# A change to a kernel

A Trainium2 kernel in Tile. Each change is traced through the code before it is run; then its result is given, and at the end why.

## The inputs

From the reference program:

~~~python
D_MODEL = 1024
BATCH = 1
SEQ = 1024
DEPTH = 1
CHUNK = 64
EPS = 1e-6
D_MIX = D_MODEL
CONV_K = 4
SSD_HEADS = 8
SSD_HEAD_DIM = 64
SSD_DIM = SSD_HEADS * SSD_HEAD_DIM
SSD_GROUPS = 2
SSD_STATE = 128
SSD_CONV_DIM = SSD_DIM + 2 * SSD_GROUPS * SSD_STATE
ATT_HEADS = 4
ATT_KV_HEADS = 2
ATT_HEAD_DIM = 64
ATT_DIM = ATT_HEADS * ATT_HEAD_DIM
ATT_KV_DIM = ATT_KV_HEADS * ATT_HEAD_DIM
WINDOW = 128
WIN_CHUNKS = WINDOW // CHUNK
GDN_HEADS = 4
GDN_HEAD_K = 64
GDN_HEAD_V = 64
GDN_KDIM = GDN_HEADS * GDN_HEAD_K
GDN_DIM = GDN_HEADS * GDN_HEAD_V
GDN_CONV_DIM = 2 * GDN_KDIM + GDN_DIM
FF = ((8 * D_MODEL // 3 + 255) // 256) * 256
IN_SIZES = (ATT_DIM, ATT_KV_DIM, ATT_KV_DIM,
            SSD_DIM, SSD_CONV_DIM, SSD_HEADS,
            GDN_CONV_DIM, GDN_DIM, GDN_HEADS, GDN_HEADS)
IN_COLS = sum(IN_SIZES)
kernel_name = "hybrid_ssd_swa_gdn_sandwich_block"
_drawn_inputs = setup_inputs
def setup_inputs(seed: int = 0) -> dict:
    key = jax.random.key(seed)
    ks = jax.random.split(key, 24)
    L = DEPTH
    def nrm(k, shape, scale):
        return jax.random.normal(k, shape, jnp.float32) * scale
    def gain(k, shape):
        return 1.0 + 0.05 * jax.random.normal(k, shape, jnp.float32)
    def dt_bias_init(k, shape):
        u = jax.random.uniform(k, shape, jnp.float32, math.log(1e-3), math.log(1e-1))
        dtv = jnp.exp(u)
        return dtv + jnp.log(-jnp.expm1(-dtv))
    def a_log_init(k, shape):
        return jnp.log(jax.random.uniform(k, shape, jnp.float32, 1.0, 16.0))
    return {
        "x": nrm(ks[0], (BATCH, SEQ, D_MODEL), 1.0),
        "pre_mix_norm": gain(ks[1], (L, D_MODEL)),
        "post_mix_norm": gain(ks[2], (L, D_MODEL)),
        "pre_ffn_norm": gain(ks[3], (L, D_MODEL)),
        "post_ffn_norm": gain(ks[4], (L, D_MODEL)),
        "w_in": nrm(ks[5], (L, D_MODEL, IN_COLS), D_MODEL ** -0.5),
        "w_out": nrm(ks[6], (L, D_MIX, D_MODEL), D_MIX ** -0.5),
        "attn_sinks": nrm(ks[7], (L, ATT_HEADS), 0.5),
        "ssd_conv_w": nrm(ks[8], (L, CONV_K, SSD_CONV_DIM), CONV_K ** -0.5),
        "ssd_conv_b": nrm(ks[9], (L, SSD_CONV_DIM), 0.01),
        "ssd_dt_bias": dt_bias_init(ks[10], (L, SSD_HEADS)),
        "ssd_A_log": a_log_init(ks[11], (L, SSD_HEADS)),
        "ssd_D": 1.0 + 0.1 * jax.random.normal(ks[12], (L, SSD_HEADS), jnp.float32),
        "ssd_norm_w": gain(ks[13], (L, SSD_DIM)),
        "gdn_conv_w": nrm(ks[14], (L, CONV_K, GDN_CONV_DIM), CONV_K ** -0.5),
        "gdn_dt_bias": dt_bias_init(ks[15], (L, GDN_HEADS)),
        "gdn_A_log": a_log_init(ks[16], (L, GDN_HEADS)),
        "gdn_norm_w": gain(ks[17], (L, GDN_HEAD_V)),
        "ffn_w_gate": nrm(ks[18], (L, D_MODEL, FF), D_MODEL ** -0.5),
        "ffn_w_up": nrm(ks[19], (L, D_MODEL, FF), D_MODEL ** -0.5),
        "ffn_w_down": nrm(ks[20], (L, FF, D_MODEL), FF ** -0.5),
    }
def setup_inputs(seed=0):
    import zlib
    import numpy as np
    out = dict(_drawn_inputs(seed))
    spreads = {}
    factors = {'attn_sinks': 64.0,
     'ssd_conv_b': 5.464,
     'gdn_dt_bias': 34.68,
     'gdn_norm_w': 3.663,
     'gdn_A_log': 8.0}
    for name, (base, spread) in spreads.items():
        noise = np.random.default_rng([zlib.crc32(name.encode()), seed]).standard_normal(out[name].shape)
        drawn = base * np.exp(spread * noise) if base else spread * noise
        out[name] = __import__('jax').numpy.asarray(drawn.astype(out[name].dtype))
    for name, factor in factors.items():
        out[name] = (out[name] * factor).astype(out[name].dtype)
    return out
~~~

## The kernel

This version passes the check below. Parts that the changes do not touch are left out, as marked.

~~~python
import math
from contextlib import ExitStack
import numpy as np
import concourse.bass as bass
import concourse.tile as tile
from concourse import mybir
F32 = mybir.dt.float32
F32R = mybir.dt.float32r
AF = mybir.ActivationFunctionType
ALU = mybir.AluOpType
PSUM = bass.MemoryType.PSUM
DRAM = bass.MemoryType.DRAM
AX = mybir.AxisListType.X
P = 128
SEQ = 1024
D = 1024
KB = D // P
HT = 512
NT = HT // P
FF = 2816
NF = FF // P
EPS = 1e-6
NEG = -1e30
GT = 4
ACTS = 17
KQS = 2
SB = 2
WC = 544
# ... lines 29 to 40 stand in the diff
O_AQ, O_AK, O_AV, O_Z, O_X, O_DT, O_G, O_GZ, O_GB, O_GA = (
    0, 256, 384, 512, 1024, 2048, 2056, 2824, 3080, 3084)
INS = ["x", "pre_mix_norm", "post_mix_norm", "pre_ffn_norm", "post_ffn_norm", "w_in", "w_out",
       "attn_sinks", "ssd_conv_w", "ssd_conv_b", "ssd_dt_bias", "ssd_A_log", "ssd_D", "ssd_norm_w",
       "gdn_conv_w", "gdn_dt_bias", "gdn_A_log", "gdn_norm_w", "ffn_w_gate", "ffn_w_up",
# ... lines 46 to 62 left out
def trunk(ctx, tc, a):
    nc = tc.nc
    dma = nc.sync.dma_start
    act = nc.scalar.activation
    vec, pool, pe = nc.vector, nc.gpsimd, nc.tensor
    stt = vec.scalar_tensor_tensor
# ... lines 69 to 81 stand in the diff
    ps_at = ph1.enter_context(tc.tile_pool(name="ps_at", bufs=2, space=PSUM))
# ... lines 83 to 88 stand in the diff
    with tc.high_priority():
        dma(cst[:, 0:128], a["consts"][:, 0:128])
    ident, upper, ones, neg_dist = cst[:, 0:128], cst[:, 128:256], cst[:, 256:384], cst[:, 384:640]
    mhalf = perm.tile([P, 8], F32, name="mhalf")
    pool.memset(mhalf, -0.5)
# ... lines 94 to 106 left out
    def load_rest():
        dma(cst[:, 128:], a["consts"][:, 128:640])
        tmp = cpool.tile([P, HT + 3], F32, tag="cb", name="ctmp")
        dma(tmp[:, 0:140], a["consts"][:, 640:780])
        act(out=ident_r, in_=ident, func=AF.Copy)
        act(out=mask_r, in_=tmp[:, 0:128], func=AF.Copy)
        act(out=sel_r, in_=tmp[0:24, 128:140], func=AF.Copy)
# ... lines 114 to 131 left out
        for nm, b0, c0 in (("gdn", 8, 0), ("gdn", 11, 384), ("ssd", 0, 0), ("ssd", 4, 512)):
            n = 3 if nm == "gdn" else 4
            cw = cpool.tile([P, HT + 3], F32, tag="cb", name=f"cw_{nm}{c0}")
            if nm == "gdn":
                pool.memset(cw[0:5, 0:n * P], 0.0)
            dma(cw[0:4, 0:n * P], a[f"{nm}_conv_w"][0][:, c0:c0 + n * P])
            if nm == "ssd":
                dma(cw[4:5, 0:n * P], a["ssd_conv_b"][:, c0:c0 + n * P])
# ... lines 140 to 142 left out
        act(out=wconv.rearrange("p b k -> p (b k)"), in_=pt[:, 0:70], func=AF.Copy, scale=0.5)
    def bc(ap, n):
        return ap[:, :, None].to_broadcast([ap.shape[0], ap.shape[1], n])
    def rsq(v, n, stream="mm"):
        r = small.tile([P, 8], F32, tag=f"rsq_{stream}", name="rsq")
        pool.tensor_tensor(r[:, 0:n], v, mhalf[:, 0:n], op=ALU.pow)
        return r[:, 0:n]
    def split_eng():
        cnt[0] += 1
        return pool if phase[0] == 1 and cnt[0] % 2 else vec
    def split_piece(name, n, width, hi, lo, fill):
        def v(t):
            return t[:, 0:n * width].rearrange("p (k c) -> p k c", k=n)
        with tc.high_priority():
            raw = wpool.tile([P, WC], F32, tag="wr", name=f"wr_{name}")
            for dst, src in fill:
                dma(v(raw)[:, :, dst:dst + src.shape[1]], src.rearrange("(k p) c -> p k c", p=P))
            act(out=v(hi), in_=v(raw), func=AF.Copy)
# ... lines 161 to 168 stand in the diff
        for k0 in range(0, kb, n0):
            n = min(n0, kb - k0)
            nm = f"{name}{k0}"
            out += split_piece(nm, n, width, *(tiles or wpair)(nm),
                               [(dst, src[k0 * P:(k0 + n) * P]) for dst, src in srcs])
        return out
    def gemm_rows(ps, hl, wp, tsl):
        for k, ((hi, lo), (whi, wlo)) in enumerate(zip(hl, wp)):
            pe.matmul(ps, hi[:, tsl], whi, start=k == 0, stop=False)
            pe.matmul(ps, hi[:, tsl], wlo, start=False, stop=False)
            pe.matmul(ps, lo[:, tsl], whi, start=False, stop=k == len(wp) - 1)
    def gemm(ps, wp, hl):
        for k, ((whi, wlo), (hi, lo)) in enumerate(zip(wp, hl)):
            pe.matmul(ps, whi, hi, start=k == 0, stop=False)
            pe.matmul(ps, whi, lo, start=False, stop=False)
            pe.matmul(ps, wlo, hi, start=False, stop=k == len(wp) - 1)
    def split_alloc(name, hp):
        return [(hp.tile([P, HT], F32R, tag="hhi", name=f"hhi_{name}{k}", bufs=KB),
                 hp.tile([P, HT], F32R, tag="hlo", name=f"hlo_{name}{k}", bufs=KB))
                for k in range(KB)]
    def split_T(name, nats, t0, out, wcols, streams=("mm",)):
        n = len(nats)
        s = slice(t0 * P, (t0 + n) * P)
        for i, k0 in enumerate(range(0, KB, NT // n)):
# ... lines 193 to 197 left out
            for e in range(NT // n):
# ... lines 199 to 201 left out
                act(out=out[k][0][:, s], in_=q, func=AF.Copy, scale=w)
                stt(out=out[k][1][:, s], in0=q, scalar=w, in1=f32(out[k][0][:, s]),
                    op0=ALU.mult, op1=ALU.subtract)
    def cols_of(xt):
        return lambda k: xt[:, k * P:(k + 1) * P]
    def halves_of(o):
        return lambda k: o[k // 4][:, k % 4 * P:(k % 4 + 1) * P]
    def pair_of(xt):
        return [xt[:, 0:HT], xt[:, HT:D]]
    def rms_scale(t_nat):
        ss = small.tile([P, 2], F32, tag="ss", name="ss")
        for g in range(2):
            junk = jpool[0].tile([P, 512], mybir.dt.bfloat16, tag=jpool[1], name="junk", bufs=1)
            act(out=junk, in_=t_nat[:, g * 512:(g + 1) * 512], func=AF.Square,
                accum_out=ss[:, g:g + 1])
        return mean_rsq(ss, "mm")
    def mean_rsq(ss, name):
        v = small.tile([P, 1], F32, tag="ssv", name="ssv")
        vec.tensor_reduce(v, ss, axis=AX, op=ALU.add)
        vec.tensor_scalar(v, v, 1.0 / D, EPS, op0=ALU.mult, op1=ALU.add)
        return rsq(v, 1)
    w_in = a["w_in"][0]
    x_in = a["x"][0]
# ... lines 225 to 231 stand in the diff
    stp = ph1.enter_context(tc.tile_pool(name="stp", bufs=1))
    cpool = ph1.enter_context(tc.tile_pool(name="cpool", bufs=2))
    jpool[:] = [cpool, "junk"]
    carry = stp.tile([P, 14, 3], F32, name="carry")
    S_bd = stp.tile([P, 2, P], F32, name="S_bd")
# ... lines 237 to 239 left out
    def load_norm(h):
        def load(t):
            xt = npool.tile([P, D], F32, tag="nat", name=f"x_{h}{t}")
            r0 = h * HT + t * P
            dma(xt, x_in[r0:r0 + P])
            return xt
        xts = []
        with tc.high_priority():
            for t in range(NT):
                if h == 0 and t == 2:
                    break
                xts.append(load(t))
                if h == 0 and t == 0:
                    dma(nw8[:, 0:P], a["pre_mix_norm"][0].rearrange("(k p) -> k p", p=P))
        for t in range(len(xts), NT):
            xts.append(load(t))
        hT = split_alloc(f"a{h}", hpool)
# ... lines 257 to 259 left out
        for step in STEPS if h == 0 else (NT,):
            nats = []
            for xt in xts[t0:t0 + step]:
                r = rms_scale(xt)
                for g in range(2):
                    s = slice(g * HT, (g + 1) * HT)
                    vec.tensor_scalar(xt[:, s], xt[:, s], r, None, op0=ALU.mult)
                nats.append(cols_of(xt))
            split_T(f"a{h}", nats, t0, hT, 0, ("gd", "sd", "at", "mm") if h == 0 else ("mm",))
            t0 += step
        return hT
    def proj(h, hT, name, parts):
        wp = piece(f"{name}{h}", parts, KB)
        ps = ps_mm.tile([P, HT], F32, tag="mm", name=f"mm_{name}{h}")
        gemm(ps, wp, hT)
        return ps
    def proj_rows(h, hT, name, parts, width, evac):
        wp = piece(f"{name}{h}", parts, KB, width)
        for t in range(NT):
            ps = ps_mm.tile([P, HT], F32, tag="mm", name=f"mm_{name}{h}{t}")
            gemm_rows(ps[:, 0:width], hT, wp, slice(t * P, (t + 1) * P))
            evac(t, ps)
    def conv_block(h, hT, name, col, b, out):
        ps = proj(h, hT, name, [(0, w_in[:, col:col + P])])
# ... lines 284 to 288 left out
        act(out=cb[:, 3:], in_=ps, func=AF.Copy)
# ... lines 290 to 292 left out
        act(out=u, in_=ps, func=AF.Identity, scale=wconv[:, b, 3:4], bias=wconv[:, b, 4:5])
        for i in (2, 1, 0):
            stt(out=u, in0=cb[:, i:i + HT], scalar=wconv[:, b, i:i + 1], in1=u,
# ... lines 296 to 298 left out
        stt(out=out, in0=th, scalar=1.0, in1=u, op0=ALU.add, op1=ALU.mult)
    def gate_rows(h, hT, name, parts, width, more=None):
        out = [ablk(f"{name}{h}{i}") for i in range(2)]
        tiles = [out[t // 2][:, t % 2 * 256:(t % 2 + 1) * 256] for t in range(NT)]
        def evac(t, ps):
            th = cpool.tile([P, HT + 3], F32, tag="cb", name=f"gth_{name}{h}{t}")[:, 0:256]
            act(out=th, in_=ps[:, 0:256], func=AF.Tanh, scale=0.5)
            stt(out=tiles[t], in0=th, scalar=1.0, in1=ps[:, 0:256], op0=ALU.add, op1=ALU.mult)
            if more is not None:
                more(t, ps)
        proj_rows(h, hT, name, parts, width, evac)
        return tiles
    def ablk(name):
        return apool.tile([P, HT], F32, tag="act", name=name)
    def decay_block(h, hT):
        dtn = hsm.tile([P, NT, 16], F32, tag="dtn", name=f"dtn{h}", bufs=1)
        gz = gate_rows(h, hT, "gz", [(0, w_in[:, O_GZ:O_GZ + 264]), (264, w_in[:, O_DT:O_DT + 8])], 272,
                       lambda t, ps: act(out=dtn[:, t, :], in_=ps[:, 256:272], func=AF.Copy))
        def sm(name, c=12, dt=F32):
            return hsm.tile([P, NT, c], dt, tag=name, name=f"{name}{h}")
        def tmp(name):
            return hsm.tile([P, NT, 12], F32, tag=name, name=f"{name}{h}", bufs=1)
        y = tmp("y")
        vec.tensor_tensor(y, dtn[:, :, 4:16], row12[:, 0:1, :].to_broadcast([P, NT, 12]), op=ALU.add)
        beta = sm("beta", 4)
        act(out=beta, in_=dtn[:, :, 0:4], func=AF.Tanh, scale=0.5)
        vec.tensor_scalar(beta, beta, 1.0, 0.5, op0=ALU.add, op1=ALU.mult)
        ay = tmp("ay")
        stt(out=ay, in0=y, scalar=-1.0, in1=y, op0=ALU.mult, op1=ALU.max)
        e = tmp("e")
        act(out=e, in_=ay, func=AF.Exp, scale=-1.0)
        d = tmp("d")
        vec.tensor_scalar(d, e, 2.0, None, op0=ALU.add)
        vec.reciprocal(d, d)
        s = tmp("s")
        vec.tensor_tensor(s, e, d, op=ALU.mult)
        z = tmp("z")
        vec.tensor_tensor(z, s, s, op=ALU.mult)
        q = tmp("q")
        vec.tensor_scalar(q, z, 1.0 / 19.0, None, op0=ALU.mult)
        for n in (17, 15, 13, 11, 9, 7, 5, 3):
            stt(out=q, in0=q, scalar=1.0 / n, in1=z, op0=ALU.add, op1=ALU.mult)
        stt(out=q, in0=q, scalar=1.0, in1=s, op0=ALU.add, op1=ALU.mult)
        vec.tensor_scalar(y, y, 0.0, None, op0=ALU.max)
        sp = sm("sp")
        stt(out=sp, in0=q, scalar=2.0, in1=y, op0=ALU.mult, op1=ALU.add)
        da = tmp("da")
        stt(out=da, in0=sp, scalar=-1.0, in1=arow[:, None, :].to_broadcast([P, NT, 12]),
# ... lines 347 to 359 left out
        vec.tensor_tensor(dec, tot3, cs, op=ALU.subtract)
# ... lines 361 to 366 left out
        p2 = mx(f"tp_cs{h}", "gd")
# ... lines 368 to 402 left out
        vec.tensor_reduce(ssq, sq, axis=AX, op=ALU.add)
        vec.tensor_scalar(ssq, ssq, EPS, None, op0=ALU.add)
# ... lines 405 to 448 left out
    def gdn_inv(gs, vd, i):
# ... lines 450 to 461 left out
        T2 = mp([P, 8, 32], "T2")
# ... lines 463 to 468 left out
        p1 = mx(f"lx{n}", "gd")
        x1 = p1[:, 0:256].rearrange("p (h c) -> p h c", h=8)
        X = mp([P, 8, 32], "X32")
        for A in (0, 64):
            B = A + 32
# ... lines 474 to 476 left out
        p2 = mx(f"lv{n}", "gd")
# ... lines 478 to 482 left out
        for A in (64, 0):
            B = A + 32
# ... lines 485 to 487 left out
        p3 = mx(f"lX{n}", "gd")
# ... lines 489 to 492 left out
        p4 = mx(f"lV{n}", "gd")
        v3 = p4.rearrange("p (h c) -> p h c", h=8)
# ... lines 495 to 499 left out
    def gdn_scan(g, vT):
        n, t, tsl, sc, kq = g["n"], g["t"], g["tsl"], g["sc"], g["kq"]
        first = g["h"] == 0 and t == 0
# ... lines 503 to 554 left out
        vec.tensor_reduce(s4, sq, axis=AX, op=ALU.add)
        rq2 = small.tile([P, 4], F32, tag="grq2", name=f"grq2{n}")
        pool.tensor_tensor(rq2, g["rq"], g["rq"], op=ALU.mult)
        vec.tensor_tensor(s4, s4, rq2, op=ALU.mult)
# ... lines 559 to 562 left out
        vec.tensor_tensor(oo, oo, bc(cm, 64), op=ALU.mult)
        pool.tensor_tensor(oo, oo, gz, op=ALU.mult)
        dma(mixd[g["h"] * NT + t][:, 768:1024], oo.rearrange("p h d -> p (h d)"))
    def ssd_tile(h, t, g, sc, xT, BT, CT, z):
        n = f"{h}{t}{g}"
        first, last = h == 0 and t == 0, h == 1 and t == NT - 1
        tsl = slice(t * P, (t + 1) * P)
        hs, as_ = slice(4 * g, 4 * g + 4), slice(4 * g + 4, 4 * g + 8)
        def s256(tag, bufs=SB):
# ... lines 572 to 608 left out
        vec.tensor_tensor(y, yd, xd, op=ALU.add)
        vec.tensor_tensor(y, y, v4(z), op=ALU.mult)
        ss = small.tile([P, 1], F32, tag="sss", name=f"sss{n}")
# ... lines 612 to 614 left out
        vec.tensor_scalar(y, y, r, None, op0=ALU.mult)
        dma(mixd[h * NT + t][:, 256 + g * 256:512 + g * 256], y.rearrange("p h d -> p (h d)"))
    def att_tile(h, t, kv, aq, ak, av, prev):
        n = f"{h}{t}{kv}"
        first = h == 0 and t == 0
# ... lines 620 to 623 left out
        def s2(tag):
            return small.tile([P, 2], F32, tag=tag, name=f"{tag}{n}", bufs=2)
# ... lines 626 to 640 left out
        m, nm, es, sm = s2("am"), s2("anm"), s2("aes"), s2("asm")
        vec.tensor_reduce(m, sc_[:, :, k0:], axis=AX, op=ALU.max)
        stt(out=m, in0=m, scalar=0.125, in1=sinks[:, hs], op0=ALU.mult, op1=ALU.max)
# ... lines 644 to 649 left out
        vec.tensor_tensor(sm, sm, es, op=ALU.add)
        vec.reciprocal(sm, sm)
        pT = mpool.tile([P, 2, 2, P], F32, tag="apT", name=f"apT{n}")
        kts = [1] if first else [0, 1]
# ... lines 654 to 657 left out
        act(out=pT[:, kts[0]:], in_=pp[:, kts[0]:], func=AF.Copy)
# ... lines 659 to 671 left out
        dma(mixd[h * NT + t][:, kv * P:(kv + 1) * P], o.rearrange("p h d -> p (h d)"))
    att_prev = [None]
    cols = lambda c: w_in[:, c:c + P]
    def half(h, hT, order):
# ... lines 676 to 684 left out
        def values():
            vT = st["v"] = []
            for b in range(2):
                vT.append(ablk(f"gv{h}{b}"))
# ... lines 689 to 693 left out
        def ssd_blocks(g):
            blk = st[g] = {}
            for nm, b in (("B", 4 + g), ("C", 6 + g), ("x0", 2 * g), ("x1", 2 * g + 1)):
                blk[nm] = ablk(f"{nm}{h}{g}")
                conv_block(h, hT, f"{nm}{g}", O_X + b * P, b, blk[nm])
            blk["z"] = gate_rows(h, hT, f"z{g}",
                                 [(0, w_in[:, O_Z + g * 256:O_Z + (g + 1) * 256])], 256)
        def ssd(g, t):
            blk = st[g]
            ssd_tile(h, t, g, st["sc"], (blk["x0"], blk["x1"]), blk["B"], blk["C"], blk["z"][t])
        def att_blocks():
            aq = []
            for b in range(2):
                ps = proj(h, hT, f"aq{b}", [(0, w_in[:, b * 64:b * 64 + 64]),
                                            (64, w_in[:, 128 + b * 64:192 + b * 64])])
                aq.append(ablk(f"aq{h}{b}"))
                act(out=aq[b], in_=ps, func=AF.Copy)
            ps = proj(h, hT, "ak", [(0, cols(O_AK))])
            ak = ablk(f"ak{h}")
            act(out=ak, in_=ps, func=AF.Copy)
            ps = proj(h, hT, "av", [(0, cols(O_AV))])
            avT = cpool.tile([P, HT + 3], F32, tag="cb", name=f"avT{h}")[:, 0:HT]
            act(out=avT, in_=ps, func=AF.Copy)
# ... lines 717 to 720 left out
            act(out=av, in_=ps.rearrange("p (t c) -> p t c", t=NT), func=AF.Copy)
# ... lines 722 to 729 left out
        steps = dict(K=keys, V=values, G=scan, S=ssd_blocks, s=ssd, A=att_blocks, a=att, N=after)
        for step in order.split():
            steps[step[0]](*[int(c) for c in step[1:]])
        return st.get("next")
    def block(name, h, mT, hT, gw, ntile, wtiles, otile, rows, pair, streams):
        step = 2 if pair else NT
        for t0 in range(0, NT, step):
            nats = []
            for t in range(t0, t0 + step):
                mt = ntile(f"mixn{h}{t}")
                for e in range(2):
                    dma(mt[e], mixd[h * NT + t][:, e * HT:(e + 1) * HT])
                nats.append(halves_of(mt))
            split_T(f"m{h}", nats, t0, mT, 16, streams[:1])
        rows = rows()
        ng = D // gw
        o = [[] for _ in range(NT)]
        ss = [small.tile([P, ng], F32, tag=f"oss{ng}", name=f"oss{h}{t}", bufs=NT) for t in range(NT)]
        for g in range(ng):
            c0 = g * gw
            wp = piece(f"wo{h}{g}", [(0, a["w_out"][0][:, c0:c0 + gw])], KB, gw, wtiles)
            for t in range(NT):
                r0 = h * NT + t
                if g == ng - 1:
                    xt = npool.tile([P, D], F32, tag="nat", name=f"res{h}{t}")
                    dma(xt, x_in[r0 * P:(r0 + 1) * P])
                ps = ps_mm.tile([P, HT], F32, tag="mm", name=f"mm_o{h}{g}{t}")[:, 0:gw]
                gemm_rows(ps, mT, wp, slice(t * P, (t + 1) * P))
                if c0 % HT == 0:
                    o[t].append(otile(f"o{h}{g}{t}", t, c0 // HT))
                q = slice(c0 % HT, c0 % HT + gw)
                vec.tensor_tensor(o[t][-1][:, q], ps, rows[c0 // HT][:, q], op=ALU.mult)
                junk = jpool[0].tile([P, 512], mybir.dt.bfloat16, tag=jpool[1], name="junko", bufs=1)
                act(out=junk[:, 0:gw], in_=ps, func=AF.Square, accum_out=ss[t][:, g:g + 1])
                if g < ng - 1:
                    continue
                r = mean_rsq(ss[t], name)
# ... lines 767 to 773 stand in the diff
                    if e < SC:
                        act(out=o[t][e], in_=src, func=AF.Copy, scale=r)
                    else:
                        vec.tensor_scalar(o[t][e], src, r, None, op0=ALU.mult)
                if t % 2:
                    split_T(f"f{h}", [halves_of(o[t - 1]), halves_of(o[t])], t - 1, hT, 8, streams[1:])
        return hT
    def norm_rows(src, tiles):
        for g in range(2):
            dma(tiles[g], src[:, g * HT:(g + 1) * HT].to_broadcast([P, HT]))
        return tiles
    hT = load_norm(0)
    load_rest()
    hT = half(0, hT, ORD[0])
    half(1, hT, ORD[1])
    mT = split_alloc("m0", hpool)
    mT_h0 = block("o0", 0, mT, mT, 256, lambda nm: pair_of(npool.tile([P, D], F32, tag="nat", name=nm)), wpair, lambda nm, t, g: ablk(nm),
# ... lines 791 to 829 stand in the diff
        turn[0] += 1
        whi, wlo = wt
        for k, (hi, lo) in enumerate(hb[blk]):
            s = slice(k * P, (k + 1) * P)
            pe.matmul(ps, whi[:, s], hi, start=k == 0, stop=False)
            pe.matmul(ps, whi[:, s], lo, start=False, stop=False)
            pe.matmul(ps, wlo[:, s], hi, start=False, stop=k == KH - 1)
        return ps
    def keep(nm, ps):
# ... lines 839 to 992 stand in the diff
        nprod[0] += 1
# ... lines 994 to 1002 stand in the diff
            (ah, al), (bh, bl) = parts[i]
            s = slice(j * P, (j + 1) * P)
            pe.matmul(ps[j], ah[:, s], bh, start=i == 0, stop=False)
            pe.matmul(ps[j], ah[:, s], bl, start=False, stop=False)
# ... lines 1007 to 1048 stand in the diff
            act(out=dst[j], in_=ps, func=AF.Copy)
# ... lines 1050 to 1072 stand in the diff
        r = mean_rsq(sums[t], f"f{t}")
# ... lines 1074 to 1094 stand in the diff
    nc = bacc.Bacc("TRN2", target_bir_lowering=False, num_devices=1)
    arrays, args = {}, {}
    def add(name, arr):
        arr = np.ascontiguousarray(arr)
        arrays[f"in_{name}_dram"] = arr
        args[name] = nc.dram_tensor(f"in_{name}_dram", arr.shape, mybir.dt.from_np(arr.dtype),
# ... lines 1101 to 1109 left out
    args["out"] = nc.dram_tensor("out_0_dram", (1, SEQ, D), F32, kind="ExternalOutput").ap()
    with tile.TileContext(nc, schedule_with_timeline_sim=True) as tc:
        with ExitStack() as ctx:
            trunk(ctx, tc, args)
    r = run_bass_kernel_spmd(nc, [arrays], core_ids=[0])
    return r.results[0]["out_0_dram"]
~~~

## The check

Each version is built for the chip and then run in the instruction-level simulator with its race detector on. The run must end, and the outputs must be finite and agree with the reference within bounds. A version can fail by a data race, a semaphore race, a deadlock, NaN or inf, wrong values, a read of memory that it has not written, or a refusal by the build. The simulator fills memory that was never written with NaN and refuses most reads of bytes that still belong to an earlier tile. Tile gives a tile its slot at its first write; tiles of one tag take their slots in the order in which the code first writes them, while other ready work may be reordered; a deadlock over slots is found when the kernel is built.

## Change 1, to the kernel above

~~~diff
--- before.py
+++ after.py
@@ -29,12 +29,11 @@
 ORD = ("K V G0 G1 G2 G3 S0 s00 s01 s02 s03 S1 s10 s11 s12 s13 A N a0 a1 a2 a3",
        "K V G0 G1 G2 G3 S0 s00 s01 s02 s03 S1 s10 s11 s12 s13 A a0 a1 a2 a3")
 STEPS = (1, 1, 2)
-EARLY = 2
-WS = 8
+EARLY = 0
+WS = 6
 BIG = 40
-TMP = 14
+TMP = 13
 RAW = 4
-WS1 = 6
 SC = 1
 CG = P // (GT * 16)
 CW = 32 // CG
@@ -69,13 +68,13 @@
     def f32(ap):
         return ap.bitcast(F32)
     perm = ctx.enter_context(tc.tile_pool(name="perm", bufs=1))
-    wsp = [None]
     hpool = ctx.enter_context(tc.tile_pool(name="hpool", bufs=1))
     small = ctx.enter_context(tc.tile_pool(name="small", bufs=3))
     dpool = ctx.enter_context(tc.tile_pool(name="dpool", bufs=1, space=DRAM))
     ps_mm = ctx.enter_context(tc.tile_pool(name="ps_mm", bufs=2, space=PSUM))
+    wpool = ctx.enter_context(tc.tile_pool(name="wpool", bufs=3))
+    wsp = ctx.enter_context(tc.tile_pool(name="wsp", bufs=WS))
     ph1 = ExitStack()
-    wpool = ph1.enter_context(tc.tile_pool(name="wpool", bufs=3))
     npool = ph1.enter_context(tc.tile_pool(name="npool", bufs=4))
     ps_gd = ph1.enter_context(tc.tile_pool(name="ps_gd", bufs=2, space=PSUM))
     ps_sd = ph1.enter_context(tc.tile_pool(name="ps_sd", bufs=2, space=PSUM))
@@ -83,6 +82,7 @@
     banks = {"mm": ps_mm, "gd": ps_gd, "sd": ps_sd, "at": ps_at}
     jpool = [None, None]
     phase, cnt = [1], [0]
+    out_dma = nc.scalar.dma_start
     def mx(name, stream="mm"):
         return banks[stream].tile([P, 512], F32, tag=stream, name=name)
     cst = perm.tile([P, 640], F32, name="cst")
@@ -161,8 +161,7 @@
             split_eng().tensor_tensor(v(lo), v(raw), f32(v(hi)), op=ALU.subtract)
         return [(v(hi)[:, k], v(lo)[:, k]) for k in range(n)]
     def wpair(name):
-        return [wsp[0].tile([P, WC if phase[0] == 1 else 512], F32R, tag=tg, name=f"{tg}_{name}")
-                for tg in ("wh", "wl")]
+        return [wsp.tile([P, WC], F32R, tag=tg, name=f"{tg}_{name}") for tg in ("wh", "wl")]
     def piece(name, srcs, kb, width=P, tiles=None):
         out = []
         n0 = WC // width
@@ -225,7 +224,6 @@
     mixd = [dpool.tile([P, D], F32, name=f"mixd{t}") for t in range(2 * NT)]
     x1d = [dpool.tile([P, D], F32, name=f"x1d{t}") for t in range(2 * NT)]
     apool = ph1.enter_context(tc.tile_pool(name="apool", bufs=ACTS))
-    wsp[0] = ph1.enter_context(tc.tile_pool(name="wsp1", bufs=WS1))
     kqpool = ph1.enter_context(tc.tile_pool(name="kqpool", bufs=KQS))
     hsm = ph1.enter_context(tc.tile_pool(name="hsm", bufs=2))
     mpool = ph1.enter_context(tc.tile_pool(name="mpool", bufs=1))
@@ -767,7 +765,7 @@
                 for e in range(2):
                     s = slice(e * 512, (e + 1) * 512)
                     stt(out=xt[:, s], in0=o[t][e], scalar=r, in1=xt[:, s], op0=ALU.mult, op1=ALU.add)
-                dma(x1d[r0], xt)
+                out_dma(x1d[r0], xt)
                 r = rms_scale(xt)
                 for e in range(2):
                     src = xt[:, e * HT:(e + 1) * HT]
@@ -791,39 +789,35 @@
                 lambda: norm_rows(a["post_mix_norm"], [cpool.tile([P, HT + 3], F32, tag="cb", name=f"pm_row0{g}")[:, 0:HT]
                                           for g in range(2)]), False, ("mm", "sd", "at"))
     ph1.close()
+    phase[0] = 2
+    ph2t = ctx.enter_context(tc.tile_pool(name="ph2t", bufs=1, reuse_waits="tile"))
     ph2 = ctx.enter_context(tc.tile_pool(name="ph2", bufs=1, reuse_waits="tile"))
     banks["tp"] = ctx.enter_context(tc.tile_pool(name="ps_tp", bufs=2, space=PSUM, reuse_waits="tile"))
     banks["f"] = ctx.enter_context(tc.tile_pool(name="ps_f", bufs=4, space=PSUM, reuse_waits="tile"))
-    jpool[:] = [ph2, "junk"]
+    jpool[:] = [ph2t, "junk"]
     wg, wu, wd = a["ffn_w_gate"][0], a["ffn_w_up"][0], a["ffn_w_down"][0]
     out = a["out"][0]
     NP = NF // 2
     KH = KB // 2
+    add, sub, mul = ALU.add, ALU.subtract, ALU.mult
+    tt = vec.tensor_tensor
     def big(nm, dt=F32R):
         return ph2.tile([P, HT], dt, tag="big", name=nm, bufs=BIG)
     def tmp(nm):
-        return ph2.tile([P, HT], F32, tag="tmp", name=nm, bufs=TMP)
+        return ph2t.tile([P, HT], F32, tag="tmp", name=nm, bufs=TMP)
+    def raw(nm, dt=F32):
+        return ph2t.tile([P, D], dt, tag="raw", name=nm, bufs=RAW)
     def nat(nm):
-        return ph2.tile([P, D], F32, tag="nat", name=nm, bufs=2)
-    def raw(nm):
-        return ph2.tile([P, D], F32, tag="raw", name=nm, bufs=RAW)
-    def wtile(nm):
-        return [ph2.tile([P, HT], F32R, tag=tg, name=f"{tg}_{nm}", bufs=WS) for tg in ("wh", "wl")]
+        return ph2t.tile([P, D], F32, tag="nat", name=nm, bufs=2)
     def split(nm, v, tiles=None):
-        hi, lo = tiles or wtile(nm)
+        hi, lo = tiles or [t[:, 0:HT] for t in wpair(nm)]
         shape = lambda t: t.rearrange("p (k c) -> p k c", k=v.shape[1]) if len(v.shape) == 3 else t
         act(out=shape(hi), in_=v, func=AF.Copy)
-        vec.tensor_tensor(shape(lo), v, f32(shape(hi)), op=ALU.subtract)
+        tt(shape(lo), v, f32(shape(hi)), op=sub)
         return hi, lo
-    fd = [[dpool.tile([P, HT], F32, name=f"fd{f}{h}") for h in range(2)] for f in range(NF)]
+    fd = [[dpool.tile([P, HT], F32, name=f"fd{i}{n}") for n in range(7)] for i in range(NP)]
+    early_d = [[dpool.tile([P, HT], F32, name=f"es{i}{n}") for n in range(2)] for i in range(EARLY)]
     hb = {"11": mT_h0[0:KH], "21": mT_h0[KH:KB]}
-    def ffn_load(nm, w, i):
-        R = [raw(f"{nm}r{i}{e}") for e in range(2)]
-        v = [r.rearrange("p (k c) -> p k c", k=KH) for r in R]
-        with tc.high_priority():
-            for e in range(2):
-                dma(v[e], w[e * HT:(e + 1) * HT, i * 256:(i + 1) * 256].rearrange("(k p) c -> p k c", p=P))
-        return {"11": v[0][:, :, 0:P], "21": v[0][:, :, P:256], "12": v[1][:, :, 0:P], "22": v[1][:, :, P:256]}
     turn = [0]
     def prod(nm, wt, blk):
         ps = mx(nm, ("f", "tp", "f", "mm")[turn[0] % 4])
@@ -839,154 +833,167 @@
         t = tmp(nm)
         act(out=t, in_=ps, func=AF.Copy)
         return t
-    def ffn_early(nm, w, i):
+    def ffn_early(nm, w, i, e):
         n = f"{nm}{i}"
-        A = {}
+        parts = []
+        for h, b in enumerate(("11", "12")):
+            q = tmp(f"{n}q{h}").rearrange("p (k c) -> p k c", k=KH)
+            dma(q, w[h * HT:(h + 1) * HT, i * 256:i * 256 + P].rearrange("(k p) c -> p k c", p=P))
+            t = ph2t.tile([P, D], F32R, tag="nat", name=f"{n}w{h}", bufs=2)
+            parts.append(split(f"{n}_{b}", q, (t[:, 0:HT], t[:, HT:D])))
+        s1 = keep(f"{n}s1", prod(f"{n}p1", parts[0], "11"))
+        out_dma(early_d[i][e], s1)
+        c11 = tmp(f"{n}c11")
+        tt(c11, prod(f"{n}p2", parts[1], "21"), s1, op=add)
+        return c11
+    def ffn_pair(nm, w, i, e):
+        n = f"{nm}{i}"
+        R = [raw(f"{n}r{h}") for h in range(2)]
+        v = [r.rearrange("p (k c) -> p k c", k=KH) for r in R]
+        first = i >= EARLY
+        s1 = tmp(f"{n}s1")
         with tc.high_priority():
-            for e, b in enumerate(("11", "12")):
-                A[b] = tmp(f"{n}q{e}").rearrange("p (k c) -> p k c", k=KH)
-                dma(A[b], w[e * HT:(e + 1) * HT, i * 256:i * 256 + P].rearrange("(k p) c -> p k c", p=P))
-            w1, w2 = split(f"{n}_11", A["11"]), split(f"{n}_12", A["12"])
-        s1 = keep(f"{n}s1", prod(f"{n}p1", w1, "11"))
-        c11 = tmp(f"{n}c11")
-        vec.tensor_tensor(c11, prod(f"{n}p2", w2, "21"), s1, op=ALU.add)
-        return c11, s1
-    def ffn_pair(nm, w, i, s1=None):
-        n = f"{nm}{i}"
-        A = ffn_load(nm, w, i)
-        t3 = tmp(f"{n}t3")
-        v3 = t3.rearrange("p (k c) -> p k c", k=KH)
-        first = s1 is None
-        with tc.high_priority():
-            w1 = split(f"{n}_11", A["11"]) if first else None
-            pool.tensor_tensor(v3, A["11"], A["21"], op=ALU.subtract)
-            pool.tensor_tensor(A["21"], A["21"], A["22"], op=ALU.add)
-            w5 = split(f"{n}_S1", A["21"])
+            for h in range(2):
+                dma(v[h], w[h * HT:(h + 1) * HT, i * 256:(i + 1) * 256].rearrange("(k p) c -> p k c", p=P))
+            a11, a21, a12, a22 = v[0][:, :, 0:P], v[0][:, :, P:256], v[1][:, :, 0:P], v[1][:, :, P:256]
+            v3 = ph2t.tile([P, HT], F32, tag="t3", name=f"{n}t3", bufs=1).rearrange("p (k c) -> p k c", k=KH)
+            w1 = split(f"{n}_11", a11) if first else None
+            tt(v3, a11, a21, op=sub)
+            tt(a21, a21, a22, op=add)
+            w5 = split(f"{n}_S1", a21)
             w7 = split(f"{n}_S3", v3)
-            pool.tensor_tensor(A["11"], A["21"], A["11"], op=ALU.subtract)
-            w6 = split(f"{n}_S2", A["11"])
-            w2 = split(f"{n}_12", A["12"]) if first else None
-            pool.tensor_tensor(A["12"], A["12"], A["11"], op=ALU.subtract)
-            w3 = split(f"{n}_S4", A["12"])
-            w4 = split(f"{n}_22", A["22"])
-        if first:
-            s1 = keep(f"{n}s1", prod(f"{n}p1", w1, "11"))
+            tt(a11, a21, a11, op=sub)
+            w6 = split(f"{n}_S2", a11)
+            w2 = split(f"{n}_12", a12) if first else None
+            tt(a12, a12, a11, op=sub)
+            w3 = split(f"{n}_S4", a12)
+            w4 = split(f"{n}_22", a22)
+        if not first:
+            dma(s1, early_d[i][e])
+        else:
+            act(out=s1, in_=prod(f"{n}p1", w1, "11"), func=AF.Copy)
         s5 = keep(f"{n}s5", prod(f"{n}p5", w5, "T1"))
         s7 = keep(f"{n}s7", prod(f"{n}p7", w7, "T3"))
         p6 = prod(f"{n}p6", w6, "T2")
         u = tmp(f"{n}u") if first else s1
-        vec.tensor_tensor(u, p6, s1, op=ALU.add)
-        pool.tensor_tensor(s7, s7, u, op=ALU.add)
-        pool.tensor_tensor(u, u, s5, op=ALU.add)
-        pool.tensor_tensor(s5, s7, s5, op=ALU.add)
+        tt(u, p6, s1, op=add)
+        tt(s7, s7, u, op=add)
+        tt(u, u, s5, op=add)
+        tt(s5, s7, s5, op=add)
         if first:
-            vec.tensor_tensor(s1, prod(f"{n}p2", w2, "21"), s1, op=ALU.add)
-        vec.tensor_tensor(u, prod(f"{n}p3", w3, "22"), u, op=ALU.add)
-        vec.tensor_tensor(s7, prod(f"{n}p4", w4, "T4"), s7, op=ALU.add)
+            tt(s1, prod(f"{n}p2", w2, "21"), s1, op=add)
+        tt(u, prod(f"{n}p3", w3, "22"), u, op=add)
+        tt(s7, prod(f"{n}p4", w4, "T4"), s7, op=add)
         return [s1 if first else None, u, s7, s5]
     def silu(t):
         if t is not None:
             act(out=t, in_=t, func=AF.Silu)
         return t
-    def gated(i, blk, g, u):
-        if g is not None:
-            vec.tensor_tensor(g, g, u, op=ALU.mult)
-            dma(fd[2 * i + blk // 2][blk % 2], g)
-    early = []
-    for i in range(EARLY):
-        g, sg = ffn_early("fg", wg, i)
-        silu(g)
-        u, su = ffn_early("fu", wu, i)
-        gated(i, 0, g, u)
-        early.append((sg, su))
     nats = []
     for t in range(NT):
         mt = [big(f"mixn1{t}{e}", F32) for e in range(2)]
-        for e in range(2):
-            dma(mt[e], mixd[NT + t][:, e * HT:(e + 1) * HT])
+        with tc.high_priority():
+            for e in range(2):
+                dma(mt[e], mixd[NT + t][:, e * HT:(e + 1) * HT])
         nats.append(halves_of(mt))
     mT = [(big(f"mhi{k}"), big(f"mlo{k}")) for k in range(KB)]
     for t0 in (0, 2):
         split_T("m1", nats[t0:t0 + 2], t0, mT, 16, ("tp", "mm"))
-    pm = norm_rows(a["post_mix_norm"], [ph2.tile([P, HT], F32, tag=f"row{g}", name=f"pm_row1{g}") for g in range(2)])
+    pm = norm_rows(a["post_mix_norm"], [ph2t.tile([P, HT], F32, tag=f"row{g}", name=f"pm_row1{g}") for g in range(2)])
+    GW = 256
+    ng = D // GW
     o = [[] for _ in range(NT)]
-    ss = [small.tile([P, 2], F32, tag="oss", name=f"oss1{t}", bufs=NT) for t in range(NT)]
-    for g in range(2):
-        wp = []
-        for k in range(KB):
-            r = tmp(f"wr_wo1{g}{k}")
-            with tc.high_priority():
-                dma(r, a["w_out"][0][k * P:(k + 1) * P, g * HT:(g + 1) * HT])
-                wp.append(split(f"wo1{g}{k}", r))
+    ss = [small.tile([P, ng], F32, tag=f"oss{ng}", name=f"oss1{t}", bufs=NT) for t in range(NT)]
+    for g in range(ng):
+        c0 = g * GW
+        wp = piece(f"wo1{g}", [(0, a["w_out"][0][:, c0:c0 + GW])], KB, GW)
         for t in range(NT):
-            if g == 1:
+            if g == ng - 1:
                 xt = nat(f"res1{t}")
                 dma(xt, x_in[(NT + t) * P:(NT + t + 1) * P])
-            ps = ps_mm.tile([P, HT], F32, tag="mm", name=f"mm_o1{g}{t}")
+            ps = ps_mm.tile([P, HT], F32, tag="mm", name=f"mm_o1{g}{t}")[:, 0:GW]
             gemm_rows(ps, mT, wp, slice(t * P, (t + 1) * P))
-            o[t].append(big(f"o1{g}{t}", F32))
-            vec.tensor_tensor(o[t][g], ps, pm[g], op=ALU.mult)
-            junk = ph2.tile([P, 512], mybir.dt.bfloat16, tag="junk", name="junko", bufs=1)
-            act(out=junk, in_=ps, func=AF.Square, accum_out=ss[t][:, g:g + 1])
-            if g == 0:
+            if c0 % HT == 0:
+                o[t].append(big(f"o1{g}{t}", F32))
+            q = slice(c0 % HT, c0 % HT + GW)
+            tt(o[t][-1][:, q], ps, pm[c0 // HT][:, q], op=mul)
+            junk = ph2t.tile([P, 512], mybir.dt.bfloat16, tag="junk", name="junko", bufs=1)
+            act(out=junk[:, 0:GW], in_=ps, func=AF.Square, accum_out=ss[t][:, g:g + 1])
+            if g < ng - 1:
                 continue
             r = mean_rsq(ss[t], "o1")
             for e in range(2):
                 s = slice(e * 512, (e + 1) * 512)
-                stt(out=xt[:, s], in0=o[t][e], scalar=r, in1=xt[:, s], op0=ALU.mult, op1=ALU.add)
-            dma(x1d[NT + t], xt)
+                stt(out=xt[:, s], in0=o[t][e], scalar=r, in1=xt[:, s], op0=mul, op1=add)
+            out_dma(x1d[NT + t], xt)
             r = rms_scale(xt)
             act(out=o[t][0], in_=xt[:, 0:HT], func=AF.Copy, scale=r)
-            vec.tensor_scalar(o[t][1], xt[:, HT:D], r, None, op0=ALU.mult)
+            vec.tensor_scalar(o[t][1], xt[:, HT:D], r, None, op0=mul)
     for n in ("22", "T1", "T2", "T3", "T4"):
         hb[n] = []
+    def put(n, k, v):
+        hb[n].append(split(f"{n}{k}", v, (big(f"hhi_{n}{k}"), big(f"hlo_{n}{k}"))))
+    f1 = []
     for k in range(KH):
-        f0 = [tmp(f"hf{e}{k}") for e in range(2)]
-        for e in range(2):
-            hi, lo = hb[("11", "21")[e]][k]
-            pool.tensor_tensor(f0[e], f32(hi), f32(lo), op=ALU.add)
-        f1 = []
+        f1.append([])
         for e in range(2):
             p = mx(f"tp_f{e}{k}", "tp")
             for t in range(NT):
                 pe.transpose(p[:, t * P:(t + 1) * P], o[t][e][:, k * P:(k + 1) * P], ident)
             w = ncol[:, 8 + e * KH + k:9 + e * KH + k]
-            f1.append(tmp(f"h1{e}{k}"))
-            act(out=f1[e], in_=p, func=AF.Copy, scale=w)
-        def put(n, v):
-            hb[n].append(split(f"{n}{k}", v, (big(f"hhi_{n}{k}"), big(f"hlo_{n}{k}"))))
-        put("22", f1[1])
-        t3 = tmp(f"hT3{k}")
-        vec.tensor_tensor(t3, f1[1], f1[0], op=ALU.subtract)
-        vec.tensor_tensor(f1[0], f1[0], f0[0], op=ALU.subtract)
-        put("T1", f1[0])
-        put("T3", t3)
-        vec.tensor_tensor(f1[1], f1[1], f1[0], op=ALU.subtract)
-        put("T2", f1[1])
-        pool.tensor_tensor(f0[1], f0[1], f1[1], op=ALU.subtract)
-        put("T4", f0[1])
+            f1[k].append(tmp(f"h1{e}{k}"))
+            act(out=f1[k][e], in_=p, func=AF.Copy, scale=w)
+    for k in range(KH):
+        (hi0, lo0), (hi1, lo1) = [[f32(v) for v in hb[b][k]] for b in ("11", "21")]
+        x = tmp(f"hx{k}")
+        tt(x, f1[k][0], hi0, op=sub)
+        tt(x, x, lo0, op=sub)
+        put("T1", k, x)
+        tt(f1[k][0], f1[k][1], f1[k][0], op=sub)
+        put("T3", k, f1[k][0])
+        tt(x, f1[k][1], x, op=sub)
+        put("T2", k, x)
+        put("22", k, f1[k][1])
+        tt(x, hi1, x, op=sub)
+        tt(x, x, lo1, op=add)
+        put("T4", k, x)
+    for i in range(EARLY):
+        g = silu(ffn_early("fg", wg, i, 0))
+        tt(g, g, ffn_early("fu", wu, i, 1), op=mul)
+        out_dma(fd[i][0], g)
     for i in range(NP):
-        sg, su = early[i] if i < EARLY else (None, None)
-        g = [silu(t) for t in ffn_pair("fg", wg, i, sg)]
-        u = ffn_pair("fu", wu, i, su)
-        for blk in range(4):
-            gated(i, blk, g[blk], u[blk])
-    pf_row = norm_rows(a["post_ffn_norm"], [ph2.tile([P, HT], F32, tag=f"row{g}", name=f"pf_row{g}") for g in range(2)])
+        g = [silu(t) for t in ffn_pair("fg", wg, i, 0)]
+        u = ffn_pair("fu", wu, i, 1)
+        if g[0] is None:
+            g[0] = u[0] = tmp(f"f11_{i}")
+            dma(g[0], fd[i][0])
+            u[0] = tmp(f"fS3_{i}")
+        else:
+            tt(g[0], g[0], u[0], op=mul)
+            out_dma(fd[i][0], g[0])
+        for blk in range(1, 4):
+            tt(g[blk], g[blk], u[blk], op=mul)
+        x11, x21, x12, x22 = g
+        out_dma(fd[i][1], x12)
+        out_dma(fd[i][2], x22)
+        tt(u[1], x21, x22, op=add)
+        out_dma(fd[i][3], u[1])
+        tt(u[0], x11, x21, op=sub)
+        out_dma(fd[i][5], u[0])
+        tt(u[2], u[1], x11, op=sub)
+        out_dma(fd[i][4], u[2])
+        tt(u[3], x12, u[2], op=sub)
+        out_dma(fd[i][6], u[3])
+    pf_row = norm_rows(a["post_ffn_norm"], [ph2t.tile([P, HT], F32, tag=f"row{g}", name=f"pf_row{g}") for g in range(2)])
     F2 = range(NP)
-    def ftile(tok, fh, i, dst):
-        dma(dst, fd[fh * NP + i][tok])
-        return dst
-    def wtil(fh, g, i, dst):
-        r0 = (fh * NP + i) * P
+    def wtil(e, g, i, dst):
+        r0 = (2 * i + e) * P
         dma(dst, wd[r0:r0 + P, g * HT:(g + 1) * HT])
         return dst
     def xtile(nm, i):
-        return hpool.tile([P, HT], F32, tag=("hhi", "hlo")[i >= KB], name=f"{nm}{i}", bufs=KB)
-    def rawt(nm, i):
-        return raw(f"{nm}{i}")[:, 0:HT]
-    X1 = X2 = Y1 = Y2 = None
+        return hpool.tile([P, HT], F32, tag=("hhi", "hlo")[i % 2], name=f"{nm}{i}", bufs=KB)
     nprod = [0]
-    def down(nm, pair, evict):
+    def down(nm, n, wfun, evict):
         ps = [mx(f"mm_{nm}{j}", "f") if nprod[0] % 2 == 0 else mx(f"mm_{nm}{j}", ("mm", "tp")[j % 2])
               for j in range(NT)]
         last = nprod[0] == 6
@@ -994,9 +1001,11 @@
         parts = []
         for i in F2:
             with tc.high_priority():
-                va, vb = pair(i)
-                parts.append((split(f"{nm}A{i}", va), split(f"{nm}B{i}", vb)))
-        cut = NP - 4 if last else NP
+                va = xtile(f"{nm}x", i)
+                dma(va, fd[i][n])
+                pa = split(f"{nm}A{i}", va)
+                parts.append((pa, split(f"{nm}B{i}", wfun(i))))
+        cut = NP - 3 if last else NP
         order = [(i, j) for i in range(cut) for j in range(NT)]
         order += [(i, j) for j in range(NT) for i in range(cut, NP)]
         for i, j in order:
@@ -1007,42 +1016,33 @@
             pe.matmul(ps[j], al[:, s], bh, start=False, stop=i == NP - 1)
             if i == NP - 1:
                 evict(j, ps[j])
-    X1, X2, Y1, Y2 = [None] * NP, [None] * NP, [None] * NP, [None] * NP
+    Y1, Y2 = [None] * NP, [None] * NP
     s1, s7, s5, u2 = [[None] * NT for _ in range(4)]
-    def p1(i):
-        X1[i] = ftile(0, 0, i, xtile("xa", i))
+    def rawt(nm, i):
+        return raw(f"{nm}{i}")[:, 0:HT]
+    def w1(i):
         Y1[i] = wtil(0, 0, i, big(f"ya{i}", F32))
-        return X1[i], Y1[i]
-    def p7(i):
-        X2[i] = ftile(1, 0, i, big(f"xb{i}", F32))
+        return Y1[i]
+    def w7(i):
         Y2[i] = wtil(0, 1, i, big(f"yb{i}", F32))
         w = wtil(1, 1, i, rawt("w22a", i))
-        ta = tmp(f"dS3{i}")
-        pool.tensor_tensor(ta, X1[i], X2[i], op=ALU.subtract)
-        vec.tensor_tensor(w, w, Y2[i], op=ALU.subtract)
-        return ta, w
-    def p5(i):
-        w = ftile(1, 1, i, rawt("f22a", i))
-        pool.tensor_tensor(X2[i], X2[i], w, op=ALU.add)
-        vec.tensor_tensor(Y2[i], Y2[i], Y1[i], op=ALU.subtract)
-        return X2[i], Y2[i]
-    def p6(i):
+        tt(w, w, Y2[i], op=sub)
+        return w
+    def w5(i):
+        tt(Y2[i], Y2[i], Y1[i], op=sub)
+        return Y2[i]
+    def w6(i):
         w = wtil(1, 1, i, rawt("w22b", i))
-        pool.tensor_tensor(X2[i], X2[i], X1[i], op=ALU.subtract)
-        vec.tensor_tensor(Y2[i], w, Y2[i], op=ALU.subtract)
-        return X2[i], Y2[i]
-    def p2(i):
-        X1[i] = ftile(0, 1, i, xtile("xc", i))
+        tt(Y2[i], w, Y2[i], op=sub)
+        return Y2[i]
+    def w2(i):
         Y1[i] = wtil(1, 0, i, big(f"yc{i}", F32))
-        return X1[i], Y1[i]
-    def p4(i):
-        w = ftile(1, 1, i, rawt("f22b", i))
-        vec.tensor_tensor(Y2[i], Y1[i], Y2[i], op=ALU.subtract)
-        return w, Y2[i]
-    def p3(i):
-        w = wtil(1, 1, i, rawt("w22c", i))
-        pool.tensor_tensor(X1[i], X1[i], X2[i], op=ALU.subtract)
-        return X1[i], w
+        return Y1[i]
+    def w4(i):
+        tt(Y2[i], Y1[i], Y2[i], op=sub)
+        return Y2[i]
+    def w3(i):
+        return wtil(1, 1, i, rawt("w22c", i))
     def copy_to(dst, alloc, nm):
         def evict(j, ps):
             dst[j] = alloc(f"{nm}{j}")
@@ -1050,23 +1050,22 @@
         return evict
     def e6(j, ps):
         u2[j] = tmp(f"du{j}")
-        vec.tensor_tensor(u2[j], ps, s1[j], op=ALU.add)
-        pool.tensor_tensor(s7[j], s7[j], u2[j], op=ALU.add)
-        pool.tensor_tensor(u2[j], u2[j], s5[j], op=ALU.add)
-        vec.tensor_tensor(s5[j], s7[j], s5[j], op=ALU.add)
-    def add_to(dst, then=None):
+        tt(u2[j], ps, s1[j], op=add)
+        tt(s7[j], s7[j], u2[j], op=add)
+        tt(u2[j], u2[j], s5[j], op=add)
+        tt(s5[j], s7[j], s5[j], op=add)
+    def add_to(dst, then):
         def evict(j, ps):
-            vec.tensor_tensor(dst[j], ps, dst[j], op=ALU.add)
-            if then:
-                then(j)
+            tt(dst[j], ps, dst[j], op=add)
+            then(j)
         return evict
     sums = {}
     def square(t, g, v):
         if t not in sums:
             sums[t] = small.tile([P, 2], F32, tag="fss", name=f"fss{t}", bufs=2 * NT)
-        junk = ph2.tile([P, 512], mybir.dt.bfloat16, tag="junk", name="junkf", bufs=1)
+        junk = ph2t.tile([P, 512], mybir.dt.bfloat16, tag="junk", name="junkf", bufs=1)
         act(out=junk, in_=v, func=AF.Square, accum_out=sums[t][:, g:g + 1])
-        vec.tensor_tensor(v, v, pf_row[g], op=ALU.mult)
+        tt(v, v, pf_row[g], op=mul)
     def finish(t, parts):
         xt = nat(f"resf{t}")
         dma(xt, x1d[t])
@@ -1074,21 +1073,21 @@
         rows = out[t * P:(t + 1) * P]
         for g in range(2):
             s = slice(g * 512, (g + 1) * 512)
-            stt(out=xt[:, s], in0=parts[g], scalar=r, in1=xt[:, s], op0=ALU.mult, op1=ALU.add)
+            stt(out=xt[:, s], in0=parts[g], scalar=r, in1=xt[:, s], op0=mul, op1=add)
         for c in [slice(0, D)] if t != NT - 1 else [slice(0, HT), slice(HT, D)]:
             dma(rows[:, c], xt[:, c])
     def last_of(t, g, v, parts):
         square(t, g, v)
         finish(t, parts)
-    down("p1", p1, copy_to(s1, lambda nm: hpool.tile([P, HT], F32, tag="hlo", name=nm, bufs=KB), "ds1"))
-    down("p7", p7, copy_to(s7, lambda nm: big(nm, F32), "ds7"))
-    down("p5", p5, copy_to(s5, tmp, "ds5"))
-    down("p6", p6, e6)
+    down("p1", 0, w1, copy_to(s1, tmp, "ds1"))
+    down("p7", 5, w7, copy_to(s7, lambda nm: big(nm, F32), "ds7"))
+    down("p5", 3, w5, copy_to(s5, lambda nm: big(nm, F32), "ds5"))
+    down("p6", 4, w6, e6)
     for j in range(NT):
         square(NT + j, 1, s5[j])
-    down("p2", p2, add_to(s1, lambda j: square(j, 0, s1[j])))
-    down("p4", p4, add_to(s7, lambda j: last_of(NT + j, 0, s7[j], (s7[j], s5[j]))))
-    down("p3", p3, add_to(u2, lambda j: last_of(j, 1, u2[j], (s1[j], u2[j]))))
+    down("p2", 1, w2, add_to(s1, lambda j: square(j, 0, s1[j])))
+    down("p4", 2, w4, add_to(s7, lambda j: last_of(NT + j, 0, s7[j], (s7[j], s5[j]))))
+    down("p3", 6, w3, add_to(u2, lambda j: last_of(j, 1, u2[j], (s1[j], u2[j]))))
 def kernel(**inputs):
     import concourse.bacc as bacc
     from concourse.bass_utils import run_bass_kernel_spmd
~~~

### Trace

1. Hunks in order.
   - Constants: `EARLY` 2→0, `WS` 8→6, `TMP` 14→13, `WS1` gone.
   - `wpool` and a real pool `wsp` (tags `wh`, `wl`) open on `ctx` before `ph1`; `wpair` always takes `[P, WC]`.
   - `out_dma` is the ACT queue; `x1d` stores use it.
   - Phase 2: pool `ph2t` takes `tmp`, `raw`, `nat`, `t3`, `row`, `junk`; `ph2` keeps `big`. `fd` becomes 11×7 DRAM tiles.
   - `ffn_pair` moves its subtractions to the vector engine, and `split` uses `wsp`.
   - The second output projection runs in 256-column groups through `piece`.
   - The T1..T4 construction is rewritten.
   - The gate loop now stores seven operands per pair.
   - `down` reads them by index; weight rows become `(2 * i + e) * P`; `cut` becomes `NP - 3`.

2. SBUF space is tight, so phase 2 is added up in bytes per partition.
   - Old: `hpool` 32768, big 40·2048 = 81920, tmp 14·2048 = 28672, nat 8192, raw 16384, `wh`/`wl` 2·8·2048 = 32768, rows 4096, junk 1024. Sum 205824.
   - New: 32768 + 81920 + tmp 26624 + nat 8192 + raw 16384 + t3 2048 + rows 4096 + junk 1024 + `wr` 3·2176 = 6528 + `wh`/`wl` 2·6·2176 = 26112. Sum 205696, which is 128 bytes less.
   - `perm` keeps its tiles. In `small` the tag `oss` disappears, because `oss1{t}` now shares `oss4` with `block`.
   - Phase 1 holds the same `wpool` and 6-deep pair pool as before, only opened earlier. PSUM holds 2+2+4 = 8 banks, the count the Trainium skill gives per partition. Space does not grow.

3. Do the 256-column projections starve `wh`? In `piece`, `n0 = WC // 256 = 2`, so KB = 8 gives four pairs per group. `gemm_rows` needs all four across the t loop. With six slots, two pairs of the next group run ahead and the others wait for matmuls of the current group, which need nothing from them. The first write to each half of `o[t][-1]` is `tt(o[t][-1][:, q], ps, ...)`: g=0 and 2 write columns 0..255, g=1 and 3 write 256..511, before the stt at g=3 reads all. `accum_out=ss[t][:, g:g + 1]` fills four columns and `mean_rsq` reduces four. That closes.

4. `ffn_pair` makes seven splits in six slots. With `EARLY = 0`, `first = i >= EARLY` is true for every i, so `w1` and `w2` always exist. Write order is w1, w5, w7, w6, w2, w3, w4; the product order is p1, p5, p7, p6, p2, p3, p4, the same sequence. w4 needs w1's slot, which p1 frees; p1 needs only w1 and `hb["11"]`. The next call's w1 takes w5's slot after p5. There is no cycle. `t3` with one buffer is released by w7's split. `raw` has four slots, two per call.

5. Are the in-place weight sums ordered correctly? `tt(v3, a11, a21, op=sub)` reads a21 before `tt(a21, a21, a22, op=add)`. Then a11 becomes a21−a11 after w1 read it, and a12 becomes a12−a11 after w2 read it. S1, S2, S3, S4 match the removed lines term by term. All operands are SBUF starting at partition 0, so the Trainium skill's held-quadrant hazard does not arise.

6. T operands, k=0. `x = f1[0] - hi0 - lo0` is T1. `f1[0] = f1[1] - f1[0]` is T3, formed after x consumed f1[0]. `x = f1[1] - x` is T2, after `put("T1", ...)` read x. "22" takes f1[1]. `hi1 - x + lo1` is T4. These equal the old formulas. The hi/lo pairs are mT_h0, written by `block`.
   Slots: eight h1 tiles plus up to four hx are 12 of 13 tmp.
   `big`: mixn 8 + mT 16 + o 8 = 32, so eight free; the ninth put tile takes a mixn slot, long since read by `split_T`. The 40 hb tiles fill 40 slots once mT is released by the projection and o by the transposes, all of which precede the puts.

7. Gate loop, i=0. `ffn_pair` returns [s1, u, s7, s5]. Is `x11, x21, x12, x22 = g` the right naming? The old store `fd[2 * i + blk // 2][blk % 2]` made blk 1 feature 2i, token half 1, and blk 2 feature 2i+1, token half 0. With rows as token halves, x21 = u and x12 = s7. Correct.
   Stores: index 0 x11; 1 x12; 2 x22; 3 x21+x22; 5 x11−x21; 4 (x21+x22)−x11; 6 x12 − that. The `u` buffers are overwritten only after their products: `tt(g[0], g[0], u[0], op=mul)` precedes `tt(u[0], x11, x21, op=sub)`. `g[0]` is never None, so the reload branch and `early_d` are unused.
   tmp: eight tiles per trip, 13 slots; the next gate call's four run ahead and the rest wait for stores whose inputs are ready.

8. Does pairing features 2i with 2i+1 agree with the weights? The old halves were 0..10 and 11..21; the new `r0 = (2 * i + e) * P` selects the matching rows. i=10, e=1 gives 21·128 = 2688, ending at 2816 = FF. A sum over features is unaffected by the grouping as long as both sides agree, and they do.

9. The seven calls against the old functions: p1 reads 0 with w11; p7 5 with w22−w12; p5 3 with w12−w11; p6 4 with w22−(w12−w11); p2 1 with w21; p4 2 with w21−S2; p3 6 with w22. Each match holds. `Y1[i]` is read in w5 before w2 rebinds it, and Tile keeps the `ya` tile until its last reader.

10. Slots in `down`. i-major order frees pair i after four j trips. The last product has cut 8, so i = 8, 9, 10 stay live: 3·2 = 6 pairs, exactly six slots. They fit.
    `big`: ya 11 + yb 11 + ds7 4 + ds5 4 = 30; yc adds 11, and the 41st request takes a ya slot freed in p5. tmp: ds1 4 + du 4 = 8. `xtile` uses hhi six times and hlo five times per product with eight slots each, after mT_h0's last `prod`.

11. DRAM ordering: `fd` and `x1d` are written on the ACT queue and read on the SP queue. The Trainium skill says issuing queues do not order DMAs and only the completion semaphore does. All are Tile tiles, so Tile places those waits; `dma(va, fd[i][n])` under high priority still has that dependency. Names fd{i}{n} are distinct: i ≤ 9 gives two digits, i = 10 gives three.

12. Weighing. No fault was found in arithmetic, slots or bytes. The riskiest new access is the read `dma(va, fd[i][n])` across queues, closed by tracked DRAM tiles; next is the six-slot tail, closed by `cut = NP - 3`. Left-out lines could still mention `wsp[0]`, but no printed line does. The forecast is that it passes.

Verdict before the run: it passes the check (chance of passing: 85 in 100).

### Result

The version passed the check.

## Why change 1 passed

A near version deadlocked:

~~~text
DeadlockException: Deadlock detected!
Tile resf6_12609 (needed by I-12610, InstDMACopy from kernel.py::1075) is waiting for a slot of tag 'nat' of pool 'ph2t' (bufs=2); all of that tag's slots are held by resf4_12575, resf5_12592.
[cut]
~~~

From that version to this one (the hunks that bear on the fault; 4 others are left out):

~~~diff
--- before.py
+++ after.py
@@ -934,10 +934,5 @@
     def put(n, k, v):
         hb[n].append(split(f"{n}{k}", v, (big(f"hhi_{n}{k}"), big(f"hlo_{n}{k}"))))
-    f0, f1, t3 = [], [], []
-    for k in range(KH):
-        f0.append([big(f"hf{e}{k}", F32) for e in range(2)])
-        for e in range(2):
-            hi, lo = hb[("11", "21")[e]][k]
-            tt(f0[k][e], f32(hi), f32(lo), op=add)
+    f1 = []
     for k in range(KH):
         f1.append([])
@@ -947,19 +942,20 @@
                 pe.transpose(p[:, t * P:(t + 1) * P], o[t][e][:, k * P:(k + 1) * P], ident)
             w = ncol[:, 8 + e * KH + k:9 + e * KH + k]
-            f1[k].append(big(f"h1{e}{k}", F32))
+            f1[k].append(tmp(f"h1{e}{k}"))
             act(out=f1[k][e], in_=p, func=AF.Copy, scale=w)
-        tt(f0[k][0], f1[k][0], f0[k][0], op=sub)
-        put("T1", k, f0[k][0])
     for k in range(KH):
+        (hi0, lo0), (hi1, lo1) = [[f32(v) for v in hb[b][k]] for b in ("11", "21")]
+        x = tmp(f"hx{k}")
+        tt(x, f1[k][0], hi0, op=sub)
+        tt(x, x, lo0, op=sub)
+        put("T1", k, x)
         tt(f1[k][0], f1[k][1], f1[k][0], op=sub)
         put("T3", k, f1[k][0])
-    for k in range(KH):
-        tt(f0[k][0], f1[k][1], f0[k][0], op=sub)
-        put("T2", k, f0[k][0])
-    for k in range(KH):
+        tt(x, f1[k][1], x, op=sub)
+        put("T2", k, x)
         put("22", k, f1[k][1])
-    for k in range(KH):
-        tt(f0[k][1], f0[k][1], f0[k][0], op=sub)
-        put("T4", k, f0[k][1])
+        tt(x, hi1, x, op=sub)
+        tt(x, x, lo1, op=add)
+        put("T4", k, x)
     for i in range(EARLY):
         g = silu(ffn_early("fg", wg, i, 0))
~~~

One place without any margin is the T-operand block of phase 2. `put` fills `hb` with 5 names × 4 k × 2 halves = 40 `big` tiles, all held for the gate/up products, and `BIG = 40`. So no source of the last `put` may sit in `big`. Here the sources are `f1[k].append(tmp(f"h1{e}{k}"))` and `x = tmp(f"hx{k}")`: 8 + 4 = 12 of 13 `tmp` slots. `mixn1`, `mT` and `o` have no readers left after the split, the projection and the transposes.

The near version kept its sources in the same tag: `big(f"hf{e}{k}", F32)` and `big(f"h1{e}{k}", F32)`. At `put("T4", k, f0[k][1])` with k = 3, 39 `hb` tiles plus `f0[3][1]` fill all 40 slots. The last `lo` needs a 41st, yet the instruction that writes it also reads `f0[3][1]`, so that slot cannot be freed.

The message names `nat`, not `big`, and is cut. Likely it shows the downstream effect: `resf4` and `resf5` were loaded ahead from `x1d`, their `stt` waits on products that never come, and `resf6` finds no third slot. The deciding rule, that a slot is held until its tile's last access, comes from Tile's slot rule and the count in the code. The build ended there, so nothing of the near version reached a chip.

The trace in hindsight. The forecast was right. Step 6 decided it: "The 40 hb tiles fill 40 slots" and "12 of 13 tmp" place the sources outside `big`. Step 12 nevertheless ranked the `fd` read as riskiest and did not mention this zero-margin count.

Step 7 has one false count: "the next gate call's four run ahead and the rest wait". With eight tiles held, 13 − 8 = 5 slots remain, so the next up call's `s1` can have one as well. In step 6, "the ninth put tile takes a mixn slot" guesses which freed slot is given; the total does not depend on it.

The byte sums in step 2 recount to 205824 and 205696. The pass settles that the six `wsp` slots serve `cut = NP - 3` and that the `fd` reads are ordered in the simulator; it says nothing about the chip.

To carry over. When operands kept for a whole phase fill a tag exactly, count the source of the last one too: if it shares the tag and is read by the write that needs the last slot, the build deadlocks, and the message may name a later tag.
